# A change to a kernel

A Trainium2 kernel in Tile. Each change is traced through the code before it is run; then its result is given, and at the end why.

## The inputs

From the reference program:

~~~python
D_MODEL = 1024
BATCH = 1
SEQ = 256
DEPTH = 2
GRID_W = 64
CTX_LEN = 256
N_MIXERS = 2
N_LRU_LAYERS = (DEPTH + N_MIXERS - 1) // N_MIXERS
N_ATTN_LAYERS = DEPTH // N_MIXERS
D_RNN = D_MODEL
N_LRU_BLOCKS = 8
LRU_BLOCK = D_RNN // N_LRU_BLOCKS
CONV_W = 4
LRU_C = 8.0
HEAD_DIM = 64
N_HEADS = D_MODEL // HEAD_DIM
N_KV_HEADS = 4
KV_GROUP = N_HEADS // N_KV_HEADS
ROPE_THETA = 10000.0
Q_BLOCK = 128
N_EXPERTS = 16
N_EXPERT_GROUPS = 4
EXPERTS_PER_GROUP = N_EXPERTS // N_EXPERT_GROUPS
TOP_K = 2
EXPERT_FF = 512
N_MOD = 6
EPS = 1e-6
kernel_name = "hybrid_rglru_gqa_grouped_moe_dit"
~~~

The reference program's inputs, by name, type and shape:

~~~text
x: float32 [1, 256, 1024]
c: float32 [1, 1024]
ctx: float32 [1, 256, 1024]
c_ctx: float32 [1024]
ada_w: float32 [2, 1024, 6144]
ada_b: float32 [2, 6144]
norm_mix_w: float32 [2, 1024]
norm_ffn_w: float32 [2, 1024]
lru_in_w: float32 [1, 1024, 2048]
lru_conv_w: float32 [1, 4, 1024]
lru_conv_b: float32 [1, 1024]
lru_gate_a_w: float32 [1, 2, 8, 128, 128]
lru_gate_a_b: float32 [1, 2, 1024]
lru_gate_x_w: float32 [1, 2, 8, 128, 128]
lru_gate_x_b: float32 [1, 2, 1024]
lru_lambda: float32 [1, 2, 1024]
lru_out_w: float32 [1, 1024, 1024]
attn_qkv_w: float32 [1, 1024, 1536]
attn_q_norm_w: float32 [1, 64]
attn_k_norm_w: float32 [1, 64]
attn_o_w: float32 [1, 1024, 1024]
router_w: float32 [1024, 16]
router_b: float32 [16]
moe_w1: float32 [2, 16, 1024, 512]
moe_w3: float32 [2, 16, 1024, 512]
moe_w2: float32 [2, 16, 512, 1024]
~~~

## The kernel

This version passes the check below. Parts that the changes do not touch are left out, as marked.

~~~python
import itertools
from contextlib import ExitStack
import concourse.bass as bass
import concourse.tile as tile
from concourse import mybir
from concourse._compat import with_exitstack
F32 = mybir.dt.float32
F32R = mybir.dt.float32r
BF16 = mybir.dt.bfloat16
I32 = mybir.dt.int32
AF = mybir.ActivationFunctionType
ALU = mybir.AluOpType
AX = mybir.AxisListType
ET = mybir.EngineType
D = 1024
NK = 8
E = 16
FF = 512
# ... lines 19 to 21 left out
AHEAD = 4
FAR = 8192
LEAD = 4
QT = 8
NV = 5
EARLY = [[(0, 4), (0, 5)], [(0, 6), (0, 7)], [(0, 8), (0, 9)], [(1, 0), (1, 1)], [(1, 2), (1, 3)], [(1, 4), (1, 5)],
# ... lines 28 to 36 stand in the diff
C_J = 145
C_CG = 148
# ... lines 39 to 49 stand in the diff
                  lru_lambda, lru_out_w, attn_qkv_w, attn_q_norm_w, attn_k_norm_w, attn_o_w,
                  router_w, router_b, moe_w1, moe_w3, moe_w2, cf, out, dbg=None):
    nc = tc.nc
    PSUM = bass.MemoryType.PSUM
    cp = ctx.enter_context(tc.tile_pool(reuse_waits="tile", name="const", bufs=1))
    wp = ctx.enter_context(tc.tile_pool(reuse_waits="tile", name="weights", bufs=NW))
# ... lines 56 to 60 left out
    dp = ctx.enter_context(tc.tile_pool(reuse_waits="tile", name="dram", bufs=1, space=bass.MemoryType.DRAM))
    def bank(name="bank"):
        if "spare" in banks:
            return banks["spare"]()
        return banks["pool"].tile([128, 512], F32, tag="bank", name=name)
    def show(name, ap):
        if dbg is not None and name in dbg:
            nc.gpsimd.dma_start(dbg[name], ap)
    late = {}
# ... lines 70 to 76 stand in the diff
        jobs.append((key, parts))
    def send(pool=wp):
# ... lines 79 to 84 stand in the diff
        if key[0] in ("w1", "w2", "w3") and key[2] >= FIRST:
            i, k = key[1:]
            if (i, k) not in wanted:
                cnk, eok = counts[i]
                wanted[i, k] = (nc.values_load(cnk[0:1, k:k + 1], engines=[ET.SP], min_val=0, max_val=512),
                                nc.values_load(eok[0:1, k:k + 1], engines=[ET.SP], min_val=0, max_val=E - 1))
            kw["cond"] = wanted[i, k][0] > 0
            parts = [(0, 4096, parts(wanted[i, k][1]))]
        for lo, hi, src in parts:
            dst = t[:, lo:hi]
            nd = len(src.shape)
            if nd == 3:
                dst = dst.rearrange("p (a b) -> p a b", a=src.shape[1])
            if nd == 3:
                m = src.shape[1] // 2
                pieces = [(dst[:, :m], src[:, :m]), (dst[:, m:], src[:, m:])]
            for d1, s1 in pieces:
                ins = nc.sync.dma_start(d1, s1, **kw)
                if state.get("after") is not None and state["held"] < AHEAD:
                    state["held"] += 1
                    tc.add_manual_dep(ins.ins, state["after"].ins.name, mybir.DependencyInfo(
                        mybir.DependencyClass.Sync, mybir.DependencyReason.DATA), reason="reads before loads")
                if len(issued) >= AHEAD:
                    tc.add_manual_dep(ins.ins, issued[-AHEAD].ins.name, mybir.DependencyInfo(
                        mybir.DependencyClass.Sync, mybir.DependencyReason.DATA), reason="few loads in flight")
                issued.append(ins)
        live[key] = t, pool
    def take(key):
        return live[key][0]
    def done(key, more=True):
        pool = live.pop(key)[1]
        if more and (pool is not state.get("brief") or state["sent"] < LAST):
            send(pool)
    def mm3(pb, wh, wl, xh, xl, start, stop):
        nc.tensor.matmul(pb, wh, xh, start=start, stop=False, skip_group_check=True)
        nc.tensor.matmul(pb, wh, xl, start=False, stop=False, skip_group_check=True)
        nc.tensor.matmul(pb, wl, xh, start=False, stop=stop, skip_group_check=True)
    def ada_job(i, n):
        add_job(("ada", i, n), [(0, 4096, kview(ada_w[i], n * 512, n * 512 + 512))])
    for n in range(4):
        ada_job(0, n)
    iw = lru_in_w[0]
# ... lines 127 to 132 left out
                (2048, 4096, lru_gate_x_w[0].rearrange("d n p e -> p (d n) e")),
            ])
        for t in LATE[h]:
            ada_job(*t)
    for h in range(2):
        add_job(("out", h), [(0, 4096, kview(lru_out_w[0], h * 512, h * 512 + 512))])
    def moe_jobs(i):
        for e in range(E):
            for name, w, d in (("w1", moe_w1, 0), ("w3", moe_w3, 0), ("w2", moe_w2, 1)):
                for k in [e - d] + ([e] if d and e == E - 1 else []):
                    if 0 <= k < FIRST:
                        add_job((name, i, k), [(0, 4096, w[i, k].rearrange("(k p) f -> p k f", p=128))])
                    elif k >= FIRST:
                        add_job((name, i, k), lambda r, w=w: w[i, bass.ds(r, 1)].rearrange("o (k p) f -> p (o k) f", p=128))
    for t in sum(FILL[:2], []):
        ada_job(*t)
    moe_jobs(0)
    LAST = [key for key, _ in jobs].index(("w1", 0, E - 2))
# ... lines 151 to 157 left out
    cst = cp.tile([128, C_N], F32, name="cst")
    nc.scalar.dma_start(cst[:, 0:128], cf[:, 0:128])
    ident = cst[:, C_ID:C_ID + 128]
# ... lines 161 to 163 left out
    ip = init.enter_context(tc.tile_pool(reuse_waits="tile", name="init", bufs=1, side="right"))
# ... lines 165 to 170 left out
    for _ in range(NW):
        send()
    v1 = ip.tile([128, 128], F32, name="v1")
    v2 = ip.tile([128, 128], F32, name="v2")
    nc.gpsimd.memset(v2, 0.0)
    def rows(t, at, src):
        n = src.shape[0]
        nc.gpsimd.dma_start(t[at:at + n, :], src)
# ... lines 179 to 211 left out
    io_b = cp.tile([128, 256], BF16, name="io_b")
# ... lines 213 to 223 left out
        for dst, at in ((lt_b, C_LT), (io_b, C_IO), (dup_b, C_DUP)):
# ... lines 225 to 227 left out
    adx = ctx.enter_context(tc.tile_pool(reuse_waits="tile", name="adx", bufs=2))
    def ada_mm(i, n, more=True, ra=None):
        w = take(("ada", i, n)).rearrange("p (k f) -> p k f", k=NK)
        pa = bank()
# ... lines 232 to 260 left out
    def spread(dst, v, j, halves=range(2)):
# ... lines 262 to 311 left out
        pr = bank()
# ... lines 313 to 318 left out
    class Router:
        def __init__(self, i, chunks, pool):
            self.i, self.chunks, self.pool = i, chunks, pool
            C = len(chunks)
            self.conds = sorted({a // 2 for a in chunks})
            self.hr = dp.tile([128 * C, D], F32, name=f"hr{i}")
            self.yr = yr0 if i == 0 else out[0]
            self.lg = cp.tile([128, C, E], F32, name=f"lg{i}")
            self.gm, self.ab, self.bb = {}, {}, {}
            self.plain = len(self.conds) == 1
            for j in self.conds:
                self.gm[j] = pool.tile([128, D], F32, name=f"gm{j}", bufs=1)
                if self.plain:
                    continue
                self.ab[j] = pool.tile([128, D], F32, name=f"ab{j}", bufs=1)
                self.bb[j] = pool.tile([128, D], F32, name=f"bb{j}", bufs=1)
# ... lines 335 to 377 left out
        def turn(self, n, s):
            if s == 0:
                self.xT[n] = self.pool.tile([128, D], F32, tag="xT", name="xT", bufs=1)
            pb = bank()
            for k in range(4):
                kk = 4 * s + k
                nc.tensor.transpose(pb[:, k * 128:(k + 1) * 128], xr[:, self.chunks[n], kk * 128:(kk + 1) * 128], ident)
            if s == 0:
                nc.scalar.activation(self.xT[n][:, 0:512], pb, AF.Copy)
            else:
                nc.vector.tensor_copy(self.xT[n][:, 512:1024], pb)
        def scaled(self, dst, pb, s, vector=False):
# ... lines 390 to 403 left out
    def project_out(R, src, key, fill=()):
        C = len(R.chunks)
# ... lines 406 to 450 left out
    with tc.tile_pool(reuse_waits="tile", name="big0", bufs=1) as bp:
        hctx = ExitStack()
        hctx.enter_context(tc.manual_schedule(engines={ET.Pool}))
# ... lines 454 to 476 left out
        with tc.tile_pool(reuse_waits="tile", name="n0", bufs=2) as n0, \
# ... lines 478 to 493 left out
        with tc.tile_pool(reuse_waits="tile", name="m0", bufs=1) as mp:
# ... lines 495 to 583 left out
        with tc.tile_pool(reuse_waits="tile", name="o0", bufs=2) as op:
# ... lines 585 to 591 left out
    def moe(R, after=None):
        with ExitStack() as ctx2:
            if after is not None:
                state["brief"] = ctx2.enter_context(tc.tile_pool(reuse_waits="tile", name="weights0", bufs=1))
                send(state["brief"])
            moe_(R, ctx2.enter_context(tc.tile_pool(reuse_waits="tile", name=f"route{R.i}", bufs=1, side="right")),
# ... lines 598 to 603 left out
    def moe_(R, rp, early):
        i, chunks, conds, hr, yr, lg = R.i, R.chunks, R.conds, R.hr, R.yr, R.lg
        C = len(chunks)
        T = 128 * C
        NX = 3
        def places():
            xg = [rp.tile([128, D], F32, name=f"xg{a}") if i == 0 or a == 2 else xr[:, a, :] for a in range(NX)]
            xh = rp.tile([128, D], F32, name="xh")
            sx = [rp.tile([128, FF], F32, name=f"sx{a}") if i == 0 or a > 1 else None for a in range(4)]
            ys = [rp.tile([128, D], F32, name=f"y{a}") for a in range(3)] if i == 0 else [xr[:, 2 + a, :] for a in range(2)]
# ... lines 614 to 616 left out
        if i == 0:
            xg, xh, sx, ys = places()
        with tc.tile_pool(reuse_waits="tile", name=f"r{i}", bufs=1) as q:
# ... lines 620 to 636 left out
            def ranks(v, n, name):
# ... lines 638 to 640 left out
                gt = small([128, n, 4, 2, 4], name + "g")
# ... lines 642 to 673 left out
            cn = rp.tile([128, E], I32, name="cn")
# ... lines 675 to 679 left out
            nc.vector.tensor_copy(cn, pcn[:, 0:E])
            nc.vector.tensor_copy(cnf, pcn[:, 0:E])
            show(f"cn{i}", cn)
            gate = rp.tile([128, C, E], F32, name="gate")
            def values(lo, hi, gv):
                for s in range(3):
                    nc.vector.tensor_copy(V[:, :, lo:hi, 2 + s], gv[:, :, lo:hi])
                    if s < 2:
                        nc.vector.tensor_sub(gv[:, :, lo:hi], gv[:, :, lo:hi], V[:, :, lo:hi, 2 + s])
            def gates():
                nc.vector.tensor_reduce(mx, pm.rearrange("p (c e) -> p c e", c=C), AX.X, ALU.add)
                nc.vector.reciprocal(mx, mx)
                nc.vector.tensor_mul(gate, pm.rearrange("p (c e) -> p c e", c=C), mx.unsqueeze(2).to_broadcast([128, C, E]))
                values(0, FIRST, gate)
        if i == 1:
            R.gf = rp.tile([128, D], F32, name="gf")
            xg, xh, sx, ys = places()
        ps1v = ps1.rearrange("p (c e) -> p c e", c=C)
        work = ExitStack()
        wk = work.enter_context(tc.tile_pool(reuse_waits="tile", name=f"moe{i}", bufs=2))
        banks["ctx"].close()
        mp = work.enter_context(tc.tile_pool(reuse_waits="tile", name=f"psm{i}", bufs=2, space=PSUM))
# ... lines 702 to 756 stand in the diff
        def gather(dst, idx, rows=128):
            nc.gpsimd.indirect_dma_start(out=dst[0:rows, :], out_offset=None, in_=hr[:, :],
                                         in_offset=bass.IndirectOffsetOnAxis(ap=idx[0:rows, :], axis=0),
                                         bounds_check=T - 1, oob_is_err=False)
        def turn(src, act=True):
            for s in range(2):
                pb = mbank("tp", 2)
                for k in range(4):
                    kk = 4 * s + k
                    nc.tensor.transpose(pb[:, k * 128:(k + 1) * 128], src[:, kk * 128:(kk + 1) * 128], ident)
                dst = src[:, 512 * s:512 * s + 512]
                if R.plain:
                    R.scaled(dst, pb, s, s == 1)
                elif act:
                    nc.scalar.activation(dst, pb, AF.Copy)
                else:
                    nc.vector.tensor_copy(dst, pb)
        def up(b, hT, W1, W3, s):
            hT = hT.rearrange("p (k t) -> p k t", k=NK)
            p1, p3 = mbank("up", 2), mbank("up", 2)
            for pw, W in ((p1, W1), (p3, W3)):
                at = 0
                for v, t0, _ in BLOCKS[b][1]:
                    G, Tn, fg = 1 << v, 128 >> v, FF >> v
                    for k in range(NK):
                        for g in range(G):
                            nc.tensor.matmul(pw[g * Tn:(g + 1) * Tn, at:at + fg], hT[:, k, t0:t0 + Tn],
                                             W[:, k, g * fg:(g + 1) * fg], start=k == 0, stop=k == NK - 1,
                                             skip_group_check=True)
                    at += fg
            nc.scalar.activation(s[:, 0:at], p1[:, 0:at], AF.Silu)
            nc.vector.tensor_mul(s[:, 0:at], s[:, 0:at], p3[:, 0:at])
        def flip(b, s, tag="pa"):
            fg = sum(FF >> v for v, _, _ in BLOCKS[b][1])
            pa = mbank(tag, 1 if tag == "pa" else 2)
            for q in range(fg // 128):
                nc.tensor.transpose(pa[:, q * 128:(q + 1) * 128], s[:, q * 128:(q + 1) * 128], ident)
            for lo in range(0, fg, 256):
                nc.vector.tensor_copy(s[:, lo:min(fg, lo + 256)], pa[:, lo:min(fg, lo + 256)])
        def row(e, b, bk):
            return ys[(e + b) % 2] if i or b == 0 else ys[2]
        def down(bk, aT, W2, ls, b, e):
            y, yo, ao = row(e, b, bk), 0, 0
            for v, _, z in BLOCKS[bk][1]:
                G, Tn, nq, dg = 1 << v, 128 >> v, 4 >> v, D >> v
                order = sorted(range(4), key=lambda f: (f % nq, f))
                for h in range(2 if G == 1 else 1):
                    py = mbank("py", 2)
                    wd = min(dg, 512)
                    for at, f in enumerate(order):
                        g, q = divmod(f, nq)
                        for j in range(G):
                            nc.tensor.matmul(py[j * Tn:(j + 1) * Tn, 0:wd],
                                             aT[:, ao + q * 128 + g * Tn:ao + q * 128 + (g + 1) * Tn],
                                             W2[:, f, j * dg + h * 512:j * dg + h * 512 + wd],
                                             start=at == 0, stop=at == 3, skip_group_check=True)
                    dst, gate = y[:, yo + h * 512:yo + h * 512 + wd], ls.gt[:, z, b:b + 1]
                    if i == 1:
                        for j in range(G):
                            ps, at = slice(j * Tn, (j + 1) * Tn), j * dg + h * 512
                            nc.vector.scalar_tensor_tensor(dst[ps, :], py[ps, 0:wd], gate[ps, :], R.gf[ps, at:at + wd],
                                                           ALU.mult, ALU.mult)
                    elif h == 0:
                        nc.vector.tensor_scalar(dst, py[:, 0:wd], gate, None, ALU.mult)
                    else:
                        nc.scalar.activation(dst, py[:, 0:wd], AF.Copy, scale=gate)
                nc.gpsimd.indirect_dma_start(out=yr[:, :].rearrange("r (g f) -> (r g) f", g=G),
                                             out_offset=bass.IndirectOffsetOnAxis(ap=ls.yi[:, z, b:b + 1], axis=0),
# ... lines 825 to 847 stand in the diff
        tq = ys[1:3] if C == 4 else [ys[1][:, 512 * a:512 * a + 512] for a in range(2)]
# ... lines 849 to 861 stand in the diff
            pk = ys[0][:, 0:E * E].rearrange("p (k e) -> p k e", k=E)
            nc.vector.tensor_tensor(pk, key.unsqueeze(1).to_broadcast([128, E, E]),
                                    key.unsqueeze(2).to_broadcast([128, E, E]), ALU.is_gt)
            nc.vector.tensor_reduce(key, pk, AX.X, ALU.add)
            nc.vector.tensor_tensor(pk, key.unsqueeze(1).to_broadcast([128, E, E]),
                                    cst[:, C_RANK + 16 * i:C_RANK + 16 * i + 16].unsqueeze(2).to_broadcast([128, E, E]),
                                    ALU.is_equal)
            t = ys[1][:, 0:C * E * E].rearrange("p (c k e) -> p c k e", c=C, k=E)
            def placed(dst, src, eng=nc.vector):
                nn = src.shape[1]
                eng.tensor_mul(t[:, 0:nn], pk.unsqueeze(1).to_broadcast([128, nn, E, E]),
                               src.unsqueeze(2).to_broadcast([128, nn, E, E]))
                nc.vector.tensor_reduce(dst, t[:, 0:nn], AX.X, ALU.add)
            cnk = rp.tile([128, E], I32, name="cnk")
            eok = rp.tile([128, E], I32, name="eok")
            ck = rp.tile([128, 1, E], F32, name="ck")
            for d, src in ((cnk, cnf), (eok, cst[:, C_E:C_E + E])):
# ... lines 879 to 884 stand in the diff
                nc.gpsimd.tensor_mul(tv, pkq.unsqueeze(1).to_broadcast([128, C, E, E]),
                                     src.unsqueeze(2).to_broadcast([128, C, E, E]))
        def order_sums():
# ... lines 888 to 894 stand in the diff
            for k in range(n):
                nc.tensor.transpose(pb[:, (k % 4) * 128:(k % 4) * 128 + 128], ident, ident)
        def load_n(e):
            return nc.values_load((cn if e < FIRST else counts[i][0])[0:1, e:e + 1], engines=main, min_val=0, max_val=T)
        def beside():
            banks["spare"] = lambda: mbank("up", 2)
# ... lines 901 to 904 left out
            else:
                for a in range(2):
                    sx[a] = adx.tile([128, FF], F32, tag="ra", name=f"sx{a}")
                    nc.gpsimd.memset(sx[a], 0.0)
                yield from R.gains()
            banks.pop("spare")
        other = beside()
        work.enter_context(tc.manual_schedule(engines={ET.DVE, ET.Activation, ET.Pool, ET.SP}))
        warm = wk.tile([128, 1], F32, name="warm", bufs=1)
        busy(2)
        lists(0)
        info[0].collect(0, 2)
        busy(4)
        info[0].tokens()
        fetch(0)
        lists(1)
        info[1].collect(0, 2)
        gates()
        info[1].tokens()
        fetch(1)
        lists(2)
        next(other, None)
        busy(8)
        info[0].collect(2, NV)
        info[1].collect(2, NV)
        nc.gpsimd.memset(xh, 0.0)
        fetch_next(0)
        next(other, None)
        busy(4)
        n, nb = load_n(0), None
        turn(xg[0])
        nc.scalar.activation(warm, cnf[:, 0:1], AF.Silu)
        info[0].expand()
# ... lines 938 to 1041 stand in the diff
    def spare(name, dt=F32R):
        return wp.tile([128, 4096], dt, tag="w", name=name)
    def enter(yr):
        def pool(name, bufs=1):
            return actx.enter_context(tc.tile_pool(reuse_waits="tile", name=name, bufs=bufs))
        px = ctx.enter_context(tc.tile_pool(reuse_waits="tile", name="weights1", bufs=1))
        hlo = px.tile([128, 4096], F32R, tag="w", name="hlo1").rearrange("p (k t) -> p k t", k=NK)
# ... lines 1049 to 1053 left out
        def wide(name, dt=F32R):
            return spare(name, dt).rearrange("p (k f) -> p k f", k=NK)
# ... lines 1056 to 1058 left out
        gf = [misc[:, 2048 + 1024 * z:3072 + 1024 * z] for z in range(2)]
        n1 = ExitStack()
        yp = n1.enter_context(tc.tile_pool(reuse_waits="tile", name="n1", bufs=1))
        ys = [misc[:, 1024 * z:1024 * z + 1024] for z in range(2)] + [yp.tile([128, D], F32, name=f"y{z}") for z in (2, 3)]
        A, B = scale_vec(1, SC_M, 96, "am1"), vec(1, SH_M)
        def parts(key, hi, lo, k, low):
            w = take(key).rearrange("p (k f) -> p k f", k=NK)[:, k, :]
            nc.scalar.activation(hi[:, k, :], w, AF.Copy)
            low.tensor_sub(lo[:, k, :], w, hi[:, k, :])
        with tc.manual_schedule(engines={ET.PE, ET.Activation, ET.DVE, ET.Pool}):
# ... lines 1069 to 1097 left out
        def add(a):
            nc.vector.tensor_add(xr[:, a, :], xr[:, a, :], ys[a])
            junk = ap.tile([128, D], BF16, tag="rtmp", name="junk", bufs=1)
            ss[a] = ap.tile([128, 1], F32, tag="ss", name="ss", bufs=4)
            nc.scalar.activation(junk, xr[:, a, :], AF.Square, accum_out=ss[a])
            nc.scalar.activation(ss[a], ss[a], AF.Sqrt, bias=eps, scale=1.0 / D)
# ... lines 1104 to 1109 left out
        def turn(a):
            j, ts = a // 2, slice(a * 128, a * 128 + 128)
            pbs = [bank(), bank()]
            for h in range(2):
                for k in range(4):
                    nc.tensor.transpose(pbs[h][:, k * 128:(k + 1) * 128], ys[a][:, (4 * h + k) * 128:(4 * h + k + 1) * 128],
                                        ident)
            for h in range(2):
                m = yp.tile([128, 4, 128], F32, tag="m", name="m", bufs=2)
                for k in range(4):
                    kk = 4 * h + k
                    src = pbs[h][:, k * 128:(k + 1) * 128]
                    if h:
                        nc.scalar.activation(m[:, k, :], src, AF.Identity, bias=B[:, kk, j:j + 1], scale=A[:, kk, j:j + 1])
                    else:
                        nc.vector.tensor_scalar(m[:, k, :], src, A[:, kk, j:j + 1], B[:, kk, j:j + 1], ALU.mult, ALU.add)
                ks = slice(4 * h, 4 * h + 4)
                nc.vector.tensor_copy(hhi[:, ks, ts], m)
                (nc.vector, nc.gpsimd)[h].tensor_sub(hlo[:, ks, ts], m, hhi[:, ks, ts])
# ... lines 1129 to 1210 left out
        with tc.manual_schedule(engines={ET.PE, ET.Activation, ET.DVE, ET.Pool}):
# ... lines 1212 to 1276 left out
    class Heads:
        def __init__(self):
            self.qT, self.kT, self.kTl, self.vv, self.ap = (late[s] for s in ("qT", "kT", "kTl", "vv", "ap"))
            self.pT = spare("pT", F32).rearrange("p (z s t) -> p z s t", z=4, s=4)
            self.pe = spare("pe", F32).rearrange("p (z t) -> p z t", z=NK)
            self.pes, self.at = {}, 0
# ... lines 1283 to 1299 left out
        def flip(self, pr, u, n):
            pe = self.pes.pop((pr, u, n))
            tb = bank()
            for s in range(4):
                nc.tensor.transpose(tb[:, s * 128:(s + 1) * 128], pe[:, s * 128:(s + 1) * 128], ident)
            dst = self.pT[:, 2 * (pr % 2) + u, :, n * 128:(n + 1) * 128]
            if n == 0 and (u == 0 or pr > 3):
                nc.vector.tensor_copy(dst, tb.rearrange("p (s t) -> p s t", s=4))
            else:
                nc.scalar.activation(dst, tb.rearrange("p (s t) -> p s t", s=4), AF.Copy)
# ... lines 1310 to 1333 left out
        for _ in range(2):
# ... lines 1335 to 1337 left out
    for _ in range(WX):
        send(wx)
    with ExitStack() as _:
        with tc.tile_pool(reuse_waits="tile", name="o1", bufs=2) as op:
# ... lines 1342 to 1349 left out
def _constants():
# ... lines 1351 to 1356 left out
    for z, lane in enumerate((i % 64, i % 32, 64 + i % 32)):
        a[:, C_DUP + 128 * z:C_DUP + 128 * z + 128] = i[:, None] == lane[None, :]
# ... lines 1359 to 1361 left out
    for ax, pos in enumerate((t // 64, t % 64)):
        ang = pos.astype(np.float32)[:, None] * inv
        for n in range(2):
            co, si = np.cos(ang[n * 128:n * 128 + 128]), np.sin(ang[n * 128:n * 128 + 128])
            at = C_COS + n * 64 + ax * 32
            a[:, at:at + 16] = co
            a[:, at + 16:at + 32] = co
            at = C_SIN + n * 64 + ax * 32
            a[:, at:at + 16] = -si
            a[:, at + 16:at + 32] = si
    e = np.arange(4)
    a[:, C_LM:C_LM + 16] = (e[None, :] < e[:, None]).reshape(-1)
    a[:, C_P] = i
    for v in range(3):
        a[:, C_J + v] = FAR * (1 << v) + i // (128 >> v)
    x = np.arange(E)
    a[:, C_E:C_E + 16] = x
# ... lines 1379 to 1384 stand in the diff
        'lru_gate_a_w', 'lru_gate_a_b', 'lru_gate_x_w', 'lru_gate_x_b', 'lru_lambda', 'lru_out_w', 'attn_qkv_w',
        'attn_q_norm_w', 'attn_k_norm_w', 'attn_o_w', 'router_w', 'router_b', 'moe_w1', 'moe_w3', 'moe_w2']
_OUTS = [((1, 256, 1024), 'float32')]
def kernel(**inputs):
    import numpy as _np
# ... lines 1390 to 1395 left out
    for name in _INS + ['consts']:
        a = _constants() if name == 'consts' else _np.ascontiguousarray(inputs[name])
        arrays[f"in_{name}_dram"] = a
        args.append(nc.dram_tensor(f"in_{name}_dram", a.shape, _mybir.dt.from_np(a.dtype), kind="ExternalInput").ap())
    for i, (shape, dtype) in enumerate(_OUTS):
        dt = _mybir.dt.from_np(_np.dtype(dtype))
        args.append(nc.dram_tensor(f"out_{i}_dram", shape, dt, kind="ExternalOutput").ap())
# ... lines 1403 to 1407 left out
~~~

## The check

Each version is built for the chip and then run in the instruction-level simulator with its race detector on. The run must end, and the outputs must be finite and agree with the reference within bounds. A version can fail by a data race, a semaphore race, a deadlock, NaN or inf, wrong values, a read of memory that it has not written, or a refusal by the build. The simulator fills memory that was never written with NaN and refuses most reads of bytes that still belong to an earlier tile. Tile gives a tile its slot at its first write; tiles of one tag take their slots in the order in which the code first writes them, while other ready work may be reordered; a deadlock over slots is found when the kernel is built.

## Change 1, to the kernel above

~~~diff
--- before.py
+++ after.py
@@ -28,9 +28,11 @@
          [(0, 10), (0, 11)], []]
 LATE = [sum(EARLY[0:3], []), sum(EARLY[3:8], [])]
 FILL = [[(1, 6), (1, 7)], [(1, 8), (1, 9)], [(1, 10), (1, 11)]]
-FIRST = 4
+FIRST = 3
 ADA_AT = [32, 34]
-ORDERS = [[0, 11, 1, 10, 2, 9, 3, 8, 4, 7, 5, 6], [0, 6, 1, 7, 2, 8, 3, 9, 4, 10, 5, 11]]
+ORDERS = [[11, 0, 10, 1, 9, 2, 8, 3, 7, 4, 6, 5, 12], [2, 0, 3, 1, 4, 5, 6, 7, 8, 9, 10, 11, 12]]
+ROOM = [[192, 160, 128, 128, 96, 96, 64, 64, 64, 64, 64, 64, 32], [160, 160, 64, 64] + 9 * [32]]
+BASE, MORE = 64, 192
 C_ID = 0
 C_LM = 128
 C_P = 144
@@ -39,11 +41,20 @@
 C_E = 212
 C_KEY = 228
 C_RANK = 244
-C_N = 276
-C_LT, C_IO, C_DUP = 276, 404, 660
-C_COS, C_SIN = 1044, 1172
-C_ALL = 1300
+C_ROOM = 276
+C_N = 308
+C_LT, C_IO, C_DUP = 308, 436, 692
+C_COS, C_SIN = 1076, 1204
+C_ALL = 1332
 BLOCKS = {0: (128, [(0, 0, 0)]), 1: (64, [(1, 0, 1)]), 2: (32, [(2, 0, 2)]), 3: (96, [(1, 0, 1), (2, 64, 3)])}
+KIND = {128: 0, 64: 1, 32: 2, 96: 3}
+def room(i, k):
+    return MORE if k < FIRST else ROOM[i][ORDERS[i][k - FIRST]]
+def blocks(i, k):
+    if k < FIRST:
+        return [(KIND[BASE], 0)]
+    r = room(i, k)
+    return [(KIND[r], 0)] if r <= 128 else [(0, 0), (KIND[r - 128], 128)]
 @with_exitstack
 def hybrid_kernel(ctx: ExitStack, tc: tile.TileContext, x, c, ctxt, c_ctx, ada_w, ada_b, norm_mix_w, norm_ffn_w,
                   lru_in_w, lru_conv_w, lru_conv_b, lru_gate_a_w, lru_gate_a_b, lru_gate_x_w, lru_gate_x_b,
@@ -70,7 +81,7 @@
     jobs = []
     live = {}
     state = {"sent": 0, "held": 0}
-    counts, wanted, issued = {}, {}, []
+    counts, wanted, issued, owed = {}, {}, [], []
     def kview(w, n0, n1):
         return w[:, n0:n1].rearrange("(k p) f -> p k f", p=128)
     def add_job(key, parts):
@@ -79,6 +90,9 @@
         if state["sent"] >= len(jobs):
             return
         key, parts = jobs[state["sent"]]
+        if key[0] in ("w1", "w2", "w3") and key[2] >= FIRST and key[1] not in counts:
+            owed.append(pool)
+            return
         state["sent"] += 1
         t = pool.tile([128, 4096], F32, tag="w", name="w")
         kw = {}
@@ -702,55 +716,56 @@
         def mbank(tag, bufs):
             return mp.tile([128, 512], F32, tag=tag, name=tag, bufs=bufs)
         class Lists:
-            def __init__(self, e, b0, nb, pool, tag):
-                self.e, self.b0, self.nb, self.pool, self.tag = e, b0, nb, pool, tag
+            def __init__(self, e, bases, left=False):
+                self.e, self.bases, self.nb, self.left = e, bases, len(bases), left
             def match(self):
                 self.ohs = []
-                w, many = 128 * self.nb, 3 if C > 2 else 2
+                many = 3 if C > 2 else 2
+                self.at = [0] if self.left else self.bases
+                w = self.at[-1] + 128
                 for n in range(C):
-                    oh = wk.tile([128, w], BF16, tag=f"oh{self.tag}", name="oh", bufs=many * C if self.tag == "m" else C)
+                    oh = wk.tile([128, w], BF16, tag="oh", name="oh", bufs=many * C)
                     at = (ps1v if self.e < FIRST else psp)[:, n, self.e:self.e + 1]
-                    if self.b0 == 0:
+                    if not self.left:
                         nc.vector.tensor_scalar(oh[:, 0:w], io_b[:, 0:w], at, None, ALU.is_equal)
                     else:
-                        nc.vector.tensor_scalar(oh[:, 0:w], io_b[:, 0:w], 128.0 * self.b0, at, ALU.add, ALU.is_equal)
+                        nc.vector.tensor_scalar(oh[:, 0:w], io_b[:, 0:w], float(self.bases[0]), at, ALU.add, ALU.is_equal)
                     self.ohs.append(oh)
             def collect(self, lo=0, hi=NV):
                 if lo == 0:
-                    self.pr = mbank("ls", 1) if self.tag == "m" and self.e not in (1, 2) else mbank("py", 2)
+                    self.pr = mbank("ls", 1) if self.left or self.e not in (1, 2, 3) else mbank("py", 2)
                 w = self.nb * NV
-                for b in range(self.nb):
+                for b, at in enumerate(self.at):
                     for n in range(C):
-                        nc.tensor.matmul(self.pr[:, b * NV + lo:b * NV + hi], self.ohs[n][:, b * 128:(b + 1) * 128],
+                        nc.tensor.matmul(self.pr[:, b * NV + lo:b * NV + hi], self.ohs[n][:, at:at + 128],
                                          V[:, n, self.e, lo:hi], start=n == 0, stop=n == C - 1)
                 if hi == NV:
-                    self.r1 = wk.tile([128, w], BF16, tag=f"r1{self.tag}", name="r1", bufs=2)
+                    self.r1 = wk.tile([128, w], BF16, tag="r1", name="r1", bufs=2)
                     nc.vector.tensor_copy(self.r1, self.pr[:, 0:w])
             def tokens(self):
-                m, tag = self.nb, self.tag
+                m = self.nb
                 pr = self.pr[:, 0:m * NV].rearrange("p (e c) -> p e c", e=m)
-                f = wk.tile([128, m], F32, tag=f"ft{tag}", name="ft", bufs=1)
+                f = wk.tile([128, m], F32, tag="ft", name="ft", bufs=1)
                 nc.vector.tensor_reduce(f, pr[:, :, 0:2], AX.X, ALU.add)
-                self.gi = self.pool.tile([128, m], I32, tag=f"gi{tag}", name="gi", bufs=1 if tag == "x" else E)
+                self.gi = rp.tile([128, m], I32, tag="gi", name="gi", bufs=E)
                 nc.vector.tensor_scalar(self.gi, f, 1.0, cst[:, C_J:C_J + 1], ALU.mult, ALU.add)
             def expand(self):
-                m, w, tag = self.nb, self.nb * NV, self.tag
-                px = mbank("pa", 1) if self.e >= FIRST or tag == "x" else mbank("py", 2)
+                m, w = self.nb, self.nb * NV
+                px = mbank("pa", 1) if self.e >= FIRST or self.left else mbank("py", 2)
                 for v in range(3):
                     nc.tensor.matmul(px[:, v * w:(v + 1) * w], dup_b[:, v * 128:(v + 1) * 128], self.r1,
                                      start=True, stop=True)
-                self.r = r = wk.tile([128, 4, m, NV], F32, tag=f"r{tag}", name="r", bufs=1 if tag == "x" else 4)
+                self.r = r = wk.tile([128, 4, m, NV], F32, tag="r", name="r", bufs=4)
                 nc.vector.tensor_copy(r[:, 0].rearrange("p e c -> p (e c)"), self.r1)
                 nc.vector.tensor_copy(r[:, 1:4].rearrange("p v e c -> p (v e c)"), px[:, 0:3 * w])
             def index(self):
-                m, tag, r = self.nb, self.tag, self.r
-                bufs = 1 if tag == "x" else E
-                yi = self.pool.tile([128, 4, m], I32, tag=f"yi{tag}", name="yi", bufs=bufs)
-                f = wk.tile([128, 4, m], F32, tag=f"f{tag}", name="f", bufs=1)
+                m, r = self.nb, self.r
+                yi = rp.tile([128, 4, m], I32, tag="yi", name="yi", bufs=E)
+                f = wk.tile([128, 4, m], F32, tag="f", name="f", bufs=1)
                 nc.vector.tensor_add(f, r[:, :, :, 1], r[:, :, :, 0])
                 for z, v in enumerate((0, 1, 2, 2)):
                     nc.vector.tensor_scalar(yi[:, z], f[:, z], float(1 << v), cst[:, C_J + v:C_J + v + 1], ALU.mult, ALU.add)
-                gt = self.pool.tile([128, 4, m], F32, tag=f"gt{tag}", name="gt", bufs=bufs)
+                gt = rp.tile([128, 4, m], F32, tag="gt", name="gt", bufs=E)
                 nc.vector.tensor_add(gt, r[:, :, :, 4], r[:, :, :, 3])
                 nc.vector.tensor_add(gt, gt, r[:, :, :, 2])
                 self.yi, self.gt = yi, gt
@@ -825,23 +840,8 @@
                                              in_=y[:, yo:yo + dg], in_offset=None, bounds_check=T * G - 1,
                                              oob_is_err=False, compute_op=ALU.add)
                 yo, ao = yo + dg, ao + nq * 128
-        def pick(n, base, fn, none=None):
-            with tc.If(n > base + 64) as c0:
-                with tc.If(n > base + 96) as c1:
-                    fn(0)
-                with c1.Else():
-                    fn(3)
-            with c0.Else():
-                with tc.If(n > base + 32) as c1:
-                    fn(1)
-                with c1.Else():
-                    with tc.If(n > base) as c2:
-                        fn(2)
-                    if none is not None:
-                        with c2.Else():
-                            none()
         main = [ET.PE, ET.Activation, ET.DVE, ET.Pool]
-        info, npool = {}, {}
+        info, spent = {}, []
         psp = rp.tile([128, C, E], F32, name="psp")
         gp = rp.tile([128, C, E], F32, name="gp")
         pkq = ys[0][:, 0:E * E].rearrange("p (k e) -> p k e", k=E)
@@ -849,13 +849,18 @@
         def fetch(e):
             if R.plain and e > 1:
                 nc.gpsimd.memset(xg[e % NX], 0.0)
-            npool[e] = nc.values_load((cn if e < FIRST else counts[i][0])[0:1, e:e + 1], engines=[ET.Pool], min_val=0, max_val=T)
-            pick(npool[e], 0, lambda v: gather(xg[e % NX], info[e].gi[:, 0:1], BLOCKS[v][0]))
+            gather(xg[e % NX], info[e].gi[:, 0:1], BLOCKS[blocks(i, e)[0][0]][0])
         def fetch_next(e):
-            with tc.If(npool[e] > 128):
+            def rows(n):
                 if R.plain:
                     nc.gpsimd.memset(xh, 0.0)
-                gather(xh, info[e].gi[:, 1:2])
+                gather(xh, info[e].gi[:, 1:2], n)
+            if e < FIRST:
+                n = nc.values_load(cn[0:1, e:e + 1], engines=[ET.Pool], min_val=0, max_val=T)
+                with tc.If(n > BASE):
+                    rows(128)
+            elif len(blocks(i, e)) > 1:
+                rows(BLOCKS[blocks(i, e)[1][0]][0])
         def order():
             key = rp.tile([128, E], F32, name="key")
             nc.vector.scalar_tensor_tensor(key, cnf, 16.0, cst[:, C_KEY:C_KEY + E], ALU.mult, ALU.add)
@@ -879,6 +884,17 @@
                 placed(ck, src.unsqueeze(1))
                 nc.vector.tensor_copy(d, ck[:, 0])
             counts[i] = cnk, eok
+            spent[:] = key, ck
+            for pool in [owed.pop(0) for _ in owed[:]]:
+                send(pool)
+        def order_over():
+            t = spent[0]
+            nc.vector.tensor_sub(t, counts[i][0], cst[:, C_ROOM + 16 * i:C_ROOM + 16 * i + 16])
+            o = spent[1][:, 0, 0:1]
+            nc.vector.tensor_reduce(o, t, AX.X, ALU.max)
+            over = rp.tile([128, 1], I32, name="overi")
+            nc.vector.tensor_scalar(over, o, 0.0, None, ALU.max)
+            return over
         def order_rest():
             for at, src in zip(tq, (ps1v, gate)):
                 tv = at.rearrange("p (c k e) -> p c k e", c=C, k=E)
@@ -888,7 +904,8 @@
             for at, dst in zip(tq, (psp, gp)):
                 nc.vector.tensor_reduce(dst, at.rearrange("p (c k e) -> p c k e", c=C, k=E), AX.X, ALU.add)
         def lists(e):
-            info[e] = Lists(e, 0, 2, rp, "m")
+            bases = [0, BASE] if e < FIRST else [at for _, at in blocks(i, e)]
+            info[e] = Lists(e, bases)
             info[e].match()
         def busy(n):
             pb = mbank("tp", 2)
@@ -938,104 +955,133 @@
         info[2].collect()
         info[2].tokens()
         fetch(2)
-        lists(3)
         next(other, None)
         order()
         order_rest()
         def weights(e, *names):
             return [take((w, i, e)).rearrange("p (k f) -> p k f", k=4 if w == "w2" else NK) for w in names]
-        def rest(b, e, n, W1, W3):
-            with tc.If(n > 128 * b):
-                W2, = weights(e, "w2")
-                one = Lists(e, b, 1, wk, "x")
-                one.match()
-                one.collect()
-                one.tokens()
-                one.expand()
-                one.index()
-                gather(xh, one.gi[:, 0:1])
-                turn(xh)
-                up(0, xh, W1, W3, sr)
-                flip(0, sr, "py")
-                down(0, sr, W2, one, 0, 3 * e + 2)
-                if b + 1 < C:
-                    rest(b + 1, e, n, W1, W3)
-        sr = wk.tile([128, FF], F32, name="sr", bufs=1) if C > 2 else None
-        def ups(e, n, n1):
+        def ups(e, n):
             W1, W3 = weights(e, "w1", "w3")
-            def ahead():
-                if e + 1 < E:
-                    turn(xg[(e + 1) % NX])
-            def first(v):
-                up(v, xg[e % NX], W1, W3, sx[e % 2])
-                ahead()
-                if v == 0:
-                    with tc.If(n > 128):
-                        turn(xh)
-                        pick(n, 128, lambda v1: up(v1, xh, W1, W3, sx[2 + e % 2]))
-                        if C > 2:
-                            rest(2, e, n, W1, W3)
-            def none():
-                with tc.If(n1 > 0):
-                    ahead()
-            pick(n, 0, first, none if n1 is not None else None)
+            for (kind, at), src, dst in zip(blocks(i, e), (xg[e % NX], xh), (sx[e % 2], sx[2 + e % 2])):
+                up(kind, src, W1, W3, dst)
+            if e < FIRST:
+                with tc.If(n > BASE):
+                    turn(xh)
+                    up(0, xh, W1, W3, sx[2 + e % 2])
+                    flip(0, sx[2 + e % 2], "py")
+            if e + 1 < E:
+                turn(xg[(e + 1) % NX])
+        def flips(e):
+            for b, (kind, at) in enumerate(blocks(i, e)):
+                flip(kind, sx[2 * b + e % 2], ("pa", "py")[b])
         def downs(e, n):
             W2, = weights(e, "w2")
-            def more(v):
-                flip(v, sx[2 + e % 2], "py")
-                down(v, sx[2 + e % 2], W2, info[e], 1, e)
-            def second(v):
-                down(v, sx[e % 2], W2, info[e], 0, e)
-                if v == 0:
-                    with tc.If(n > 128):
-                        pick(n, 128, more)
-            pick(n, 0, second)
+            for b, (kind, at) in enumerate(blocks(i, e)):
+                down(kind, sx[2 * b + e % 2], W2, info[e], b, e)
+            if e < FIRST:
+                with tc.If(n > BASE):
+                    down(0, sx[2 + e % 2], W2, info[e], 1, e)
         for e in range(E + 1):
             n1 = None
             if e < E:
-                if e + 1 < E:
+                if e + 1 < FIRST:
                     n1 = load_n(e + 1)
-                ups(e, n, n1)
+                ups(e, n)
                 if e == 0:
                     info[1].expand()
-                    info[3].collect()
-                    info[3].tokens()
                     info[2].expand()
                     order_sums()
                 if e + 2 < E:
                     done(("w1", i, e))
                     done(("w3", i, e))
                 if e == 1:
+                    info[3].collect()
+                    info[3].tokens()
                     info[3].expand()
                     info[4].collect()
-                if e + 3 < E:
-                    if e > 0:
-                        info[e + 3].tokens()
-                        info[e + 3].expand()
-                        info[e + 3].index()
-                    if e == 1:
-                        info[2].index()
-                        info[3].index()
+                    info[2].index()
+                    info[3].index()
+                    lists(5)
+                if e > 0 and e + 3 < E:
+                    info[e + 3].tokens()
+                    info[e + 3].expand()
+                    info[e + 3].index()
                 if e + 1 < E:
                     fetch_next(e + 1)
-                if e + 3 < E:
+                if e == 1:
+                    fetch(3)
+                if e > 0 and e + 3 < E:
                     fetch(e + 3)
             if e > 0:
                 downs(e - 1, nb)
                 if e + 1 < E:
                     done(("w2", i, e - 1))
             if e < E:
-                flip(0, sx[e % 2])
+                flips(e)
                 if e == 0:
                     info[0].index()
                     info[1].index()
                     values(FIRST, E, gp)
+                    lists(3)
                     lists(4)
+                    over = order_over()
                 elif e + 4 < E:
                     info[e + 4].collect()
-                if e + 5 < E:
+                if e > 0 and e + 5 < E:
                     lists(e + 5)
+                if FIRST <= e + 1 < E and len(blocks(i, e + 1)) > 1:
+                    turn(xh)
             n, nb = n1, n
+        def leftover():
+            sr, wr = sx[0], xg[0]
+            def expert(w, k):
+                return w[i, k] if k < FIRST else w[i, bass.ds(eid, 1)].rearrange("o r f -> (o r) f")
+            def block(k, nk, at):
+                with tc.If(nk > at):
+                    one = Lists(k, [at], True)
+                    one.match()
+                    one.collect()
+                    one.tokens()
+                    one.expand()
+                    one.index()
+                    nc.gpsimd.memset(xh, 0.0)
+                    gather(xh, one.gi[:, 0:1])
+                    turn(xh)
+                    hT = xh.rearrange("p (k t) -> p k t", k=NK)
+                    p1, p3 = mbank("up", 2), mbank("up", 2)
+                    for kk in range(NK):
+                        for z, w in enumerate((moe_w1, moe_w3)):
+                            nc.gpsimd.dma_start(wr[:, z * FF:z * FF + FF], expert(w, k)[kk * 128:(kk + 1) * 128, :])
+                        for z, pw in enumerate((p1, p3)):
+                            nc.tensor.matmul(pw, hT[:, kk, :], wr[:, z * FF:z * FF + FF], start=kk == 0, stop=kk == NK - 1)
+                    nc.scalar.activation(sr, p1, AF.Silu)
+                    nc.vector.tensor_mul(sr, sr, p3)
+                    flip(0, sr, "pa")
+                    y, py = ys[0], [mbank("py", 2) for _ in range(2)]
+                    for f in range(4):
+                        nc.gpsimd.dma_start(wr, expert(moe_w2, k)[f * 128:(f + 1) * 128, :])
+                        for h in range(2):
+                            nc.tensor.matmul(py[h], sr[:, f * 128:(f + 1) * 128], wr[:, h * 512:h * 512 + 512],
+                                             start=f == 0, stop=f == 3)
+                    for h in range(2):
+                        hs = slice(h * 512, h * 512 + 512)
+                        if i == 1:
+                            nc.vector.scalar_tensor_tensor(y[:, hs], py[h], one.gt[:, 0, 0:1], R.gf[:, hs], ALU.mult, ALU.mult)
+                        else:
+                            nc.vector.tensor_scalar(y[:, hs], py[h], one.gt[:, 0, 0:1], None, ALU.mult)
+                    nc.gpsimd.indirect_dma_start(out=yr[:, :], out_offset=bass.IndirectOffsetOnAxis(ap=one.yi[:, 0, 0:1], axis=0),
+                                                 in_=y, in_offset=None, bounds_check=T - 1, oob_is_err=False,
+                                                 compute_op=ALU.add)
+                    if at + 128 < T:
+                        block(k, nk, at + 128)
+            most = nc.values_load(over[0:1, 0:1], engines=main, min_val=0, max_val=T)
+            with tc.If(most > 0):
+                for k in range(E):
+                    nk = load_n(k)
+                    if k >= FIRST:
+                        eid = nc.values_load(counts[i][1][0:1, k:k + 1], engines=[ET.Pool], min_val=0, max_val=E - 1)
+                    block(k, nk, room(i, k))
+        leftover()
         work.close()
         open_banks(f"psum{i + 1}")
     actx = ExitStack()
@@ -1379,6 +1425,7 @@
     a[:, C_KEY:C_KEY + 16] = np.where(x < FIRST, 65536 + 16384 * (FIRST - 1 - x), E - 1 - x)
     for i in range(2):
         a[:, C_RANK + 16 * i:C_RANK + 16 * i + 16] = list(range(FIRST)) + [FIRST + r for r in ORDERS[i]]
+        a[:, C_ROOM + 16 * i:C_ROOM + 16 * i + 16] = [room(i, k) for k in range(E)]
     a[:, C_CG:C_CG + 64] = np.repeat(128 * np.arange(4) - FAR, 16)
     return a
 _INS = ['x', 'c', 'ctx', 'c_ctx', 'ada_w', 'ada_b', 'norm_mix_w', 'norm_ffn_w', 'lru_in_w', 'lru_conv_w', 'lru_conv_b',
~~~

### Trace

1. Hunks in order.
- Constants: `FIRST` 4→3; `ORDERS` have 13 entries; new `ROOM`, `BASE`=64, `MORE`=192; `C_ROOM`=276, `C_N` 308, later offsets +32; `room`, `blocks`.
- `owed` list; `send` defers an expert job until `counts[i]` exists.
- `Lists`: `bases`, `left`; single tags `oh`, `r1`, `ft`, `gi`, `r`, `yi`, `f`, `gt`; PSUM tags `ls`, `py`, `pa`.
- `pick` removed; `spent` added.
- `fetch`, `fetch_next`: static row counts; `If(n > BASE)` for e<3.
- `order` flushes `owed`; `order_over` writes `overi`.
- `lists` passes bases.
- `ups`, `flips`, `downs`, main loop become static; `lists(3)` moves; `turn(xh)` moves; `leftover` added.
- `_constants` fills `C_ROOM`.

2. Constants. Both `ORDERS` rows are permutations of 0..12, so ranks fill 16 columns. 276+32=308; 308+128=436; +256=692; +384=1076; +128=1204; +128=1332. `ROOM` values 192 and 160 give `KIND[64]`, `KIND[32]`; all keys exist. Layer 0: k=4 (rank 0) and k=6 (rank 1) have two blocks. Layer 1: k=4 and k=6 likewise. `oh` width is 128, 64+128=192 or 256, within `io_b`. Consistent.

3. `send`. When is `("w1",0,3)` reached? `NW` is left out. If it comes before `order()`, the pool goes to `owed` and is replayed after `counts[i]` is set, so `counts[i]` is never looked up early. For layer 1, `done` is skipped for w1/w3 of experts 14, 15 and for w2 of 14, 15, as before. Each replayed send takes a slot that a `done` released or that was never used.

4. Order of list work. `order_sums()` writes `psp`, `gp` at e=0 before `lists(3)`, which reads `psp[:, n, 3]`. `values(FIRST, E, gp)` precedes `info[3].collect()` at e=1. `gates()` covers 0..2. `order_over` reads `cnk`, overwrites `key` (last read by the `is_equal` into `pk`) and `ck`; Tile orders these. All reads have writers.

5. Slots. `ls` (1 bank): `info[0]` finishes with `collect(2, NV)`; at e=1 `info[3]` uses `py`, `info[4]` takes `ls`, and its `tokens()` follows in the same trip. `r` (bufs 4): 0 before the loop, 1, 2 at e=0; `index` of 0, 1 at the end of e=0; r3 takes slot 3; r4 reuses slot 0 after `info[0].index()`; r5 slot 1. `oh` with C=2 holds 4: lists 3, 4 live together, both collected before `lists(5)`; `lists(6)` at end of e=1 follows `info[5].collect()`. `gi`, `yi`, `gt` use 16 slots for 16 experts; the `leftover` tiles reuse slots whose readers all precede them. No cycle.

6. `xg` ring. `fetch(3)` now comes at e=1 into `xg[0]`, after `ups(0)`; `turn(xg[0])` for expert 3 is in `ups(2)`. `fetch(4)` goes to `xg[1]` after `up` of expert 1 in the same trip. `fetch(15)` at e=12. Ring intact.

7. `xh`. e=2: `fetch_next(3)`, single block, nothing. e=3: `fetch_next(4)` gathers 64 rows (layer 0), `turn(xh)` at the end of trip 3, `ups(4)` reads it with kind 1. `xh` was cleared by `nc.gpsimd.memset(xh, 0.0)`, so ungathered rows hold finite stale data that lands in unused columns. For e<3, `fetch_next(e+1)` follows `ups(e)`, which holds the last reader. Ordered.

8. Overlap of blocks for e<3. Block 0 is kind 1: rows 0..63, scattered with `z=1` indices from `dup` lane `i % 64`. Block 1 matches columns 64..191, kind 0, z=0, b=1. Positions 192 and up go to `leftover` at `room`=192. No position counted twice or dropped. Padding rows get zero sums plus `FAR`, so they fall out of bounds. `flip(0, sx[2+e%2])` moved into `ups` under the same condition as `down`.

9. Unwritten rows of `xg`. `turn` transposes all 128 rows. In layer 0 (`C == 4`, not plain) `fetch` has no memset. `gather` writes at most 64 rows for experts 0..2, and skips out-of-bounds indices even there. With T=512, top-2, the mean count is 64, so an expert below 64 leaves further rows unwritten. The passing code also left rows beyond the count unwritten whenever count <128, and also transposed 128 rows. A PE transpose takes in all 128 rows; NaN rows would come through to the copies out of `pb` if present. So the passing version needs `xg` cleared somewhere; `places()` ends in lines 614 to 616, which are left out. The `if R.plain and e > 1` memset indicates first fills are handled earlier. The exposure grows only from rows count..127 to rows min(count,64)..127; an expert with count ≥128 in all three first slots is the only case the old code could have survived uncleared, which the mean of 64 makes improbable. Not decidable further from printed lines.

10. `sx` reads. `flips` now reads only `fg` columns for the kind, exactly what `up` wrote: kind 1 gives 256, kind 2 128, kind 3 384. `flip` reads all 128 partitions; kind 1 writes 2×64, kind 2 4×32, kind 3 both. `sx[2+e%2]` for k=4, 6 is written by `up` before `flips`. In layer 1 `sx[0]`, `sx[1]` are set by `beside` at the first `next(other)`. Covered.

11. Accumulation. In `up`, groups g sit in separate quadrants; kind 3 runs its second group in the same bank after the first has stopped. The Trainium skill, PSUM — Partial Sum Buffer, states that a starting matmul clears bits, not data, so finished sums survive. In `leftover`, `p1`/`p3` and `py[0]`/`py[1]` are separate banks. `collect` finishes each b group before the next starts.

12. Scatter-adds into `yr`. Previously each sat in its own `If`; now consecutive experts' `compute_op=ALU.add` DMAs are issued unconditionally, and a token appears in two experts. The Trainium skill, DMA: Bandwidth & Descriptors, warns that overlapping accumulates lose writes without a semaphore wait. All write the whole access pattern `yr[:, :]` of a pool tile or `out[0]`, so Tile records write-after-write edges; kind 3 already issued two inside one branch. In layer 1 the target is `out[0]`, tracked as for those pairs.

13. Empty ranked experts. With count 0 the weight load is skipped by `cond`, yet `up` now runs unconditionally on the slot. That would read another tile's bytes. `ROOM` lists at least 32 for every rank; a zero count among 256 tokens over skewed ranks is possible: layer 1 has 512 assignments, ranked rooms total 160+160+64+64+288=736, nine of them ≤32. `kw["cond"] = wanted[i, k][0] > 0` is unchanged. The old code had `none`, so an empty expert was foreseen, and nine experts at ≤32 signal strong skew. Whether a conditional DMA counts as a write when skipped: the Trainium skill does not say. The counts themselves cannot be computed here.

14. `leftover`. `eid` is loaded on Pool, which issues the DMAs; `wr` halves are rewritten after their matmul readers by Tile edges. `eid` is a closure variable bound before `block`. It runs only on overflow.

15. Weighing. No certain fault appears. Possible faults, by rank: a read of an unloaded weight tile for an empty expert (step 13, data-dependent); register or slot trouble at build in `leftover`; the accumulate ordering. The riskiest new access is the unconditional `up` on conditionally loaded weights; the unchanged `cond` test with nonzero counts closes it, and gate rows out of bounds drop padding. The forecast is a pass, with a stale read as the main alternative.

Verdict before the run: it passes the check (chance of passing: 60 in 100).

### Result

The version read memory that it had not written, or went out of bounds.

~~~text
RuntimeError: Attempt to read data for sbuf tensor w_15335 (id: 1436) accessed memory that's potentially conflicting with
  - w_14685 (line 97, id: 1393)
~~~

## Trying a fix

Step 13 found it. The matmuls read `w_15335` (id 1436) although `kw["cond"]` skipped its load at count 0, so its bytes still belong to `w_14685` (id 1393), allocated at line 97 in `send`. The static `up` and `down` need every ranked load, so the condition goes.

~~~diff
--- before.py
+++ after.py
@@ -100,9 +100,7 @@
             i, k = key[1:]
             if (i, k) not in wanted:
-                cnk, eok = counts[i]
-                wanted[i, k] = (nc.values_load(cnk[0:1, k:k + 1], engines=[ET.SP], min_val=0, max_val=512),
-                                nc.values_load(eok[0:1, k:k + 1], engines=[ET.SP], min_val=0, max_val=E - 1))
-            kw["cond"] = wanted[i, k][0] > 0
-            parts = [(0, 4096, parts(wanted[i, k][1]))]
+                eok = counts[i][1]
+                wanted[i, k] = nc.values_load(eok[0:1, k:k + 1], engines=[ET.SP], min_val=0, max_val=E - 1)
+            parts = [(0, 4096, parts(wanted[i, k]))]
         for lo, hi, src in parts:
             dst = t[:, lo:hi]
~~~

Every ranked `w1`, `w3` and `w2` tile is now filled from the valid expert number in `eok`, so `up` and `down` read written bytes even at count 0. Its scatter indices lie out of bounds and its gates are zero. No tile or slot is added, and one register load per expert goes. What remains is a second fault behind the first, in the shortened `xg` gathers or in `leftover`; a pass is likelier. Chance of passing: 77 in 100.

The patched version passed the check.

The pass confirms that the skipped loads brought on the refusal; it was not run on a chip. The patch cures the fault: every slot that the static `up` and `down` read is now written. It adds no ordering and keeps the change whole. It gives up the saving of `cond`, since an empty expert's three tiles are now loaded too. Neither the message nor the pass names the expert or prints its count.

## Why change 1 failed

The rule that decides is the check's: a matmul's read of bytes that still belong to an earlier tile is refused, and a skipped load writes none. Before the change `pick` guarded the readers with `tc.If(n > base)` on the same count that `cond` tested, so for an expert without tokens neither the load nor the matmuls ran.

On a chip, likely only the checker objects: an empty expert's rows carry `FAR` indices, beyond `bounds_check` with `oob_is_err=False` (not run).

The trace in hindsight. Step 13 reached the cause but left open whether a skipped conditional DMA counts as a write.

Step 15 went wrong: "the unchanged `cond` test with nonzero counts closes it". Nonzero counts were assumed; no printed line guarantees them. The `cond` test and the removed `none` branch both provided for empty experts, and nine rooms of 32 in layer 1 pointed to skewed counts. That "gate rows out of bounds drop padding" protects the values, not the read. `down` reading `W2` has the same exposure and was not named.

The unconditional scatter-adds of step 12 and `leftover` of step 14 remain in the patched version; its pass settles nothing about them on a chip.

To carry over. When a change removes runtime `If` guards around compute, check each load that still carries `cond`: its readers must run only where the load runs, or the bytes that they read must be written in another way, for instance by making the load unconditional. A data-dependent count that no line bounds above zero does not close the question.
